# Transformer block: two gated FFNs around attention and gated delta-rule mixing

A Trainium2 kernel in Tile, and a series of changes to it. Each change is traced through the code, then its result is given.

The kernel runs a feed-forward network, a mixing stage with attention and a gated delta-rule branch, and a second feed-forward network over 256 tokens and 2048 features. Weight matmuls use float32r operands split into a high and a low part, and `seven` replaces eight block products by seven on its fast pairs. Weights stream from HBM through `load`, `begin`, `split` and `prepare` into a `ready` queue that `take_weights` pops, and every take calls `tick`, which releases jobs queued by `after`. PSUM is divided into four `acc` and four `core` banks, and most SBUF work tiles come from the 22-slot `h` tag and the 8-slot `w` tag. Tile orders engines by data and slot dependencies, and `issue_after` adds queue-order edges on one engine.

## The inputs

The reference program's inputs, by name, type and shape:

~~~text
x: float32 [1, 256, 2048]
ffn1_norm: float32 [1, 2048]
ffn1_w_gate: float32 [1, 2048, 5504]
ffn1_w_up: float32 [1, 2048, 5504]
ffn1_w_down: float32 [1, 5504, 2048]
mix_norm: float32 [1, 2048]
w_in: float32 [1, 2048, 11280]
gdn_conv: float32 [1, 4, 3072]
gdn_A_log: float32 [1, 8]
gdn_dt_bias: float32 [1, 8]
gdn_out_norm: float32 [1, 128]
att_q_norm: float32 [1, 128]
att_k_norm: float32 [1, 128]
att_rel_bias: float32 [1, 8, 320]
w_branch_gdn: float32 [1, 1024, 2048]
w_branch_att: float32 [1, 1024, 2048]
w_out: float32 [1, 2048, 2048]
ffn2_norm: float32 [1, 2048]
ffn2_w_gate: float32 [1, 2048, 5504]
ffn2_w_up: float32 [1, 2048, 5504]
ffn2_w_down: float32 [1, 5504, 2048]
~~~

## The kernel

This version passes the check below. Parts that the changes do not touch are left out, as marked.

~~~python
from collections import deque
from contextlib import ExitStack
from itertools import chain
import numpy as np
import concourse.bass as bass
import concourse.tile as tile
from concourse import mybir
from concourse._compat import with_exitstack
F32 = mybir.dt.float32
F32R = mybir.dt.float32r
AF = mybir.ActivationFunctionType
ALU = mybir.AluOpType
AX = mybir.AxisListType
P = 128
T = 256
D = 2048
KD = D // P
FF = 5504
KF = FF // P
H = 8
W = H * P
EPS = 1e-6
BIG = 1e30
NB = 22
NH = 2
FAST = (0, 2, 4)
FOUR = (0, 2, 4, 6)
DOWN = (2, 4, 6)
MIX = (0, 2, 4, 6)
SECOND = (1, 3, 0, 2, 4, 5, 6, 7)
DEEP = (2, 3, 5, 6)
LAST = {"1": (1, 3), "2": (1, 3, 4)}
TAIL = {"1": ((0, 1, 2, 3, 4, 5), (0, 1, 5, 3, 4, 2)), "2": ((0, 1, 2, 3, 4, 5), (0, 5, 1, 3, 4, 2))}
APART = (0, 1, 2, 4, 3, 7, 5, 6)
FIRST = (1, 0, 3, 2, 5, 4, 7, 6)
QUAD = {2: (0, 0), 3: (1, 0), 4: (0, 1), 8: (1, 1)}
BY_GROUP = {("1", 1): FAST[:2], ("1", 2): FOUR}
STAND = (3, 4, 6, 7)
GATE = (1, 3, 0, 2, 5, 4, 6, 7)
CHUNKS = ((0, 4), (4, 8), (8, 11))
B32 = 32
ZG = (352, 352, 336)
@with_exitstack
def block_kernel(ctx: ExitStack, tc: tile.TileContext, a: dict, out: bass.AP):
    nc = tc.nc
    PS = bass.MemoryType.PSUM
    cp = ctx.enter_context(tc.tile_pool(name="const", bufs=1))
    hp = ctx.enter_context(tc.tile_pool(name="heap", bufs=NB))
    tp = ctx.enter_context(tc.tile_pool(name="tmp", bufs=2))
    sp = ctx.enter_context(tc.tile_pool(name="small", bufs=1))
    dp = ctx.enter_context(tc.tile_pool(name="dram", bufs=1, space=bass.MemoryType.DRAM))
    accp = ctx.enter_context(tc.tile_pool(name="acc", bufs=4, space=PS))
    corep = ctx.enter_context(tc.tile_pool(name="core", bufs=4, space=PS))
    def heap(shape, dt, name):
        return hp.tile(shape, dt, tag="h", name=name)
    def half_tile(shape, dt, name):
        return hp.tile(shape, dt, tag="q", name=name, bufs=NH)
    def acc_bank(name):
        return accp.tile([P, 512], F32, tag="acc", name=name)
    def core_bank(name):
        return corep.tile([P, 512], F32, tag="core", name=name)
    def f32(ap):
        return ap.bitcast(F32)
    vec = cp.tile([P, a["vec"].shape[1]], F32, name="vec")
    nc.sync.dma_start(vec, a["vec"])
    warm = cp.tile([P, 1], F32, name="warm")
    nc.vector.memset(warm, 0.0)
    nc.scalar.activation(warm, warm, AF.Square)
    xT = [heap([P, 8, T], F32, f"xT{b}") for b in range(2)]
    xd = [[dp.tile([P, 512], F32, name=f"xd{d}{t}") for t in range(2)] for d in range(4)]
    def load_x(k, n):
        nc.sync.dma_start(xT[k // 8][:, k % 8 : k % 8 + n, :], a["x"][:, k : k + n, :])
    zero = tp.tile([P, 512], mybir.dt.bfloat16, name="zero", tag="w", bufs=8)
    nc.vector.memset(zero, 0.0)
    idle_bank = core_bank("idle")
    for i in range(12):
        nc.tensor.matmul(idle_bank, zero[:, :P], zero, start=True, stop=True)
    cst = cp.tile([P, 6, P], F32, name="cst")
    ident, upper, lower, m_lo, m_up, ones = (cst[:, i, :] for i in range(6))
    hd = cp.tile([P, 2, H], F32, name="hd")
    vcol = lambda i: vec[:, i : i + 1]
    V_N = (0, KD, 2 * KD)
    V_CONV = 3 * KD
    V_QN, V_KN, V_ON = (V_CONV + 96 + i for i in range(3))
    def rsqrt(dst, v, n, nm):
        s = tp.tile([P, 32], F32, name=f"rs_s{nm}", tag="su", bufs=4)[:, :n]
        r = tp.tile([P, 32], F32, name=f"rs_r{nm}", tag="su", bufs=4)[:, :n]
        nc.scalar.activation(s, v, AF.Sqrt)
        nc.vector.reciprocal(r, s)
        nc.vector.tensor_mul(s, r, r)
        nc.vector.tensor_mul(s, s, v)
        nc.vector.tensor_scalar(s, s, -0.5, 1.5, op0=ALU.mult, op1=ALU.add)
        nc.vector.tensor_mul(dst, r, s)
    later = deque()
    def after(n, fn):
        later.append([n, fn])
    def tick():
        for job in later:
            job[0] -= 1
        while later and later[0][0] <= 0:
            later.popleft()[1]()
    def flush():
        while later:
            later.popleft()[1]()
    def split_to(hi, lo, src):
        nc.scalar.copy(hi, src)
        nc.vector.tensor_sub(lo, src, f32(hi))
    def turn(src, n, name):
        for c0 in range(0, n, 2):
            ps = core_bank(f"{name}_{c0}")
            m = min(2, n - c0)
            for c in range(m):
                for t in range(2):
                    nc.tensor.transpose(
                        ps[:, c * T + t * P : c * T + (t + 1) * P], src(t)[:, (c0 + c) * P : (c0 + c + 1) * P], ident
                    )
            yield c0, m, ps[:, : m * T].rearrange("p (c t) -> p c t", c=m)
    def act_sums(a, s):
        a0, a1, b0, b1 = a
        nc.vector.tensor_add(s[:, 0], a1, b1)
        nc.vector.tensor_sub(s[:, 1], s[:, 0], a0)
        nc.vector.tensor_sub(s[:, 2], a0, a1)
        nc.vector.tensor_sub(s[:, 3], b0, s[:, 1])
    class Xr:
        def __init__(self, nm, wi, fast=()):
            self.nm, self.wi, self.fast = nm, wi, fast
            self.blk, self.half = {}, None
            self.acc = sp.tile([P, 2, 4], F32, name=f"ssq{nm}", tag="ssq", bufs=2)
            self.rn = sp.tile([P, 2], F32, name=f"rn{nm}", tag="rn", bufs=2)
            self.half_rn = sp.tile([P, 2], F32, name=f"rh{nm}", tag="rh", bufs=2)
        def place(self, j):
            if j in self.fast:
                self.blk[j] = heap([P, 2, 8, P], F32R, f"xf{self.nm}_{j}")
            elif self.half is None:
                self.half = heap([P, 2, 2, 4, P], F32R, f"xr{self.nm}_{j}")
                self.blk[j] = self.half[:, 0]
            else:
                self.blk[j], self.half = self.half[:, 1], None
            return self.blk[j]
        def w(self, j, i):
            return vcol(V_N[self.wi] + 2 * j + i)
        def plain(self, j, src, later=None):
            b = self.place(j)
            for i in range(2):
                hi, lo = (b[:, s, 2 * i : 2 * i + 2, :].rearrange("p t x -> p (t x)") for s in range(2))
                nc.scalar.activation(hi, src(i), AF.Copy, scale=self.w(j, i))
                low = lambda i=i, hi=hi, lo=lo: nc.vector.scalar_tensor_tensor(
                    lo, src(i), self.w(j, i), f32(hi), op0=ALU.mult, op1=ALU.subtract
                )
                later.append(low) if later is not None else low()
        def scale(self, j, src, a):
            for i in range(2):
                nc.scalar.activation(
                    a[:, 2 * i : 2 * i + 2, :].rearrange("p t x -> p (t x)"), src(i), AF.Copy, scale=self.w(j, i)
                )
        def more(self, j, src, blocks=slice(4, 8)):
            a, s = (wide(f"x{x}{self.nm}{j}").rearrange("p (b x) -> p b x", x=P) for x in "as")
            self.scale(j, src, a)
            act_sums([a[:, b] for b in range(4)], s)
            for b, v in ((0, a), (4, s)):
                if b >= blocks.start:
                    split_to(self.blk[j][:, 0, b : b + 4], self.blk[j][:, 1, b : b + 4], v)
        def add(self, j, src):
            if j in self.fast:
                self.place(j)
                self.more(j, src, slice(0, 8))
            else:
                self.plain(j, src)
        def turn(self, g, xs):
            for c0, m, ps in turn(lambda t: xs[t], 4, f"xt{self.nm}{g}"):
                self.add(2 * g + c0 // 2, lambda i: ps[:, i, :])
        def square(self, g, xs, room=None):
            for t in range(2):
                sq = wide(f"sq{self.nm}_{g}{t}") if room is None else room[:, t]
                nc.scalar.activation(sq, xs[t], AF.Square, accum_out=self.acc[:, t, g : g + 1])
        def finish(self):
            v = sp.tile([P, 2], F32, name=f"nv{self.nm}", tag="nv", bufs=2)
            nc.vector.reduce_sum(v, self.acc, axis=AX.X)
            nc.vector.tensor_scalar(v, v, 1.0 / D, EPS, op0=ALU.mult, op1=ALU.add)
            rsqrt(self.rn, v, 2, f"n{self.nm}")
            if self.fast:
                nc.vector.tensor_scalar_mul(self.half_rn, self.rn, 0.5)
                nc.scalar.activation(warm, self.rn[:, 0:1], AF.Silu)
        def sums_of(self, j, i):
            return [self.blk[j][:, s, i] for s in range(2)]
# ... lines 186 to 191 left out
            def make(j):
                a, s = (wide(f"m{x}{self.nm}{j}").rearrange("p (b x) -> p b x", x=P) for x in "as")
                nc.vector.tensor_add(a, f32(self.blk[j][:, 0]), f32(self.blk[j][:, 1]))
                act_sums([a[:, b] for b in range(4)], s)
                split_to(sums[j][:, 0], sums[j][:, 1], s)
# ... lines 197 to 199 left out
        def st(self, k, t):
            return self.sums_of(k // 2, 2 * (k % 2) + t)
    def quads(blk):
        return lambda k, t: [blk[k // 4][:, k % 4, s, t * P : (t + 1) * P] for s in range(2)]
    def t_pieces(src, c0, nt, k0, k1, order=None):
        for k in order or range(k0, k1, 2):
            e = min(k + 2, k1)
            yield src[c0 : c0 + nt, :, k * P : e * P].rearrange("c p x -> p c x"), nt, e - k
    def n_pieces(src, n, kt):
        per = 1024 // n
        for k in range(0, kt, per):
            e = min(k + per, kt)
            yield src[:, k * n : e * n], n, e - k
    FG = [(c, min(4, KF - c)) for c in range(0, KF, 4)]
    def fast_pairs(f, i):
        if f == "1" and i == 0:
            return ()
        if (f, i) in BY_GROUP:
            return BY_GROUP[f, i]
        return FOUR if i + (f == "1") and any(a0 <= i < a0 + 2 for a0, _ in CHUNKS) else FAST
    def pairs_of(f, i):
        return range(KD // 2) if i else FIRST if f == "1" else SECOND
    def down_pairs(f, a1):
        return DEEP if a1 < len(FG) else LAST[f]
    def down_order(f, a1, d):
        if a1 == len(FG):
            return TAIL[f][d // 2]
        return range(KD // 2) if d else APART
# ... lines 228 to 244 left out
    def twos(pieces):
        for p in pieces:
            yield False, (p, next(pieces))
    def sevens(one, two, fast=DOWN, pairs=range(KD // 2)):
        for j, pieces in zip(pairs, zip(one, two)):
            yield j in fast, pieces
    def mixing():
# ... lines 252 to 271 left out
        for d in (0, 2):
            yield from sevens(*(t_pieces(a["wo"], 4 * (d + i), 4, 0, KD) for i in range(2)))
    weights = enumerate(plan())
    loaded, ready = deque(), deque()
    PREP, LOAD = 5, 2
    depth = [LOAD]
    def by_k(w, k):
        return w.rearrange("p (c k x) -> p c k x", k=2, x=P)[:, :, k, :]
    def load():
        i, (fast, pieces) = next(weights, (None, (None, None)))
        if pieces is None:
            return
        raw = heap([P, 2, 1024], F32, f"raw{i}")
        if 0 < i < 4:
            load_x(2 * FIRST[i], 2)
        for at, (src, n, kk) in enumerate(pieces):
            if i < 2:
                for k in range(kk):
                    nc.sync.dma_start(by_k(raw[:, at], k), src[:, :, k * P : (k + 1) * P])
            elif len(src.shape) == 3:
                nc.sync.dma_start(raw[:, at, : n * kk * P].rearrange("p (c x) -> p c x", c=n), src)
            else:
                nc.sync.dma_start(raw[:, at, : n * kk], src)
        if 3 < i < len(FIRST):
            load_x(2 * FIRST[i], 2)
        if i == 2:
            nc.sync.dma_start(ident, a["cst"][:, 0])
        if i == 9:
            nc.sync.dma_start(cst[:, 1:], a["cst"][:, 1:])
        loaded.append((i, fast, pieces, raw))
    def begin():
        while len(loaded) < 1 + depth[0] and len(loaded) < left[0]:
            load()
        left[0] -= 1
        with ExitStack() as order:
            for ins in copied:
                order.enter_context(tc.issue_after(ins))
            if loaded[0][0] - 1 in range(1, 8):
                order.enter_context(tc.issue_after(casts[loaded[0][0] - 1].ins))
            split(*loaded.popleft())
            copied.clear()
    def split(i, fast, pieces, raw):
        if i in (2, 3, 5, 6, 7, 8):
            j = FIRST[i if i < 4 else i - 1]
            xr1.plain(j, pair_of_x(j), lows)
        if not fast:
            out = []
            ms = [n * kk * (P if len(src.shape) == 3 else 1) for src, n, kk in pieces]
            cuts = [(slice(0, 2), ms[0])] if ms[0] == ms[1] else [(slice(at, at + 1), m) for at, m in enumerate(ms)]
            hl = [heap([P, 2, 1024], F32R, f"w{x}{i}") for x in "hl"]
            if i < 4:
                cuts = [(slice(at, at + 1), m) for at, m in enumerate(ms)]
            todo = [tuple(w[:, at, :m] for w in (*hl, raw)) for at, m in cuts]
            if i < 2:
                todo = [tuple(by_k(w[:, at], k) for w in (*hl, raw)) for at in range(2) for k in range(2)]
            for hi, _, src in todo:
                casts[i] = nc.scalar.copy(hi, src)
            for at, (src, n, kk) in enumerate(pieces):
                if len(src.shape) == 3:
                    n *= P
                    cols = [w[:, at, : ms[at]].rearrange("p (c k x) -> p c k x", k=kk, x=P) for w in hl]
                    cols = [[w[:, :, j, :] for j in range(kk)] for w in cols]
                else:
                    cols = [[w[:, at, j * n : (j + 1) * n] for j in range(kk)] for w in hl]
                out.append((1, (*cols, n), i))
            begun.append((todo, out))
            return
        tiled = len(pieces[0][0].shape) == 3
        n = pieces[0][1] * (P if tiled else 1)
        s = heap([P, 4, n], F32, f"s{i}")
        w1 = heap([P, 2, 2 * n], F32R, f"w{i}")
        w2 = half_tile([P, 2, n], F32R, f"v{i}")
        def by_row(w):
            if tiled:
                return w.rearrange("p b (c k x) -> p b k c x", k=2, x=P)
            return w.rearrange("p b (k n) -> p b k n", k=2)
        col = lambda w: w.rearrange("p (c x) -> p c x", x=P) if tiled else w
        R = by_row(raw[:, :, : 2 * n])
        S = s.rearrange("p b (c x) -> p b c x", x=P) if tiled else s
        nc.vector.tensor_sub(S[:, 0:2], R[:, 1], R[:, :, 0])
        nc.vector.tensor_add(S[:, 2], S[:, 1], R[:, 0, 0])
        nc.vector.tensor_sub(S[:, 3], R[:, 0, 1], S[:, 2])
        parts = [(w1[:, 0], w1[:, 1], raw[:, 0, : 2 * n]), (col(w2[:, 0]), col(w2[:, 1]), R[:, 1, 1])]
        for hi, lo, src in parts:
            nc.scalar.copy(hi, src)
        sh, sl = (heap([P, 4, n], F32R, f"s{x}{i}") for x in "hl")
        casts[i] = nc.scalar.copy(sh, s)
        parts.append((sh, sl, s))
        k = by_row(w1)
        w11, w21 = ([k[:, s, b] for s in range(2)] for b in range(2))
        t1, t3, t2, t4 = ((sh[:, b], sl[:, b]) for b in range(4))
        w22 = (w2[:, 0], w2[:, 1])
        prods = ((1, 0, w11), (2, 2, w21), (6, 5, t2), (7, 6, t3), (4, 3, t4), (5, 4, t1), (3, 7, w22))
        if i == 8:
            prods = [prods[at] for at in (0, 2, 3, 5, 1, 4, 6)]
        begun.append((parts, [(4, prods, i)]))
    begun, casts, subs, lows, copied = deque(), {}, {}, deque(), []
    taken = [0]
    def prepare():
        if not begun or (taken[0] and left[0]):
            begin()
        if len(begun) == 1 and taken[0] and left[0]:
            begin()
        todo, out = begun.popleft()
        for hi, lo, src in todo:
            last = subs[out[0][2]] = nc.vector.tensor_sub(lo, src, f32(hi))
        if lows:
            with tc.issue_after(last.ins):
                while lows:
                    lows.popleft()()
        ready.extend(out)
    left = [sum(1 for _ in plan())]
    def take_weights():
        tick()
        while sum(c for c, *_ in ready) <= min(PREP, taken[0]) and (left[0] or begun):
            prepare()
        taken[0] += 1
        _, piece, now[0] = ready.popleft()
        return piece
    now = [0]
    def behind_next():
        order = ExitStack()
        for found in (casts, subs):
            if now[0] + 1 in found:
                order.enter_context(tc.issue_after(found[now[0] + 1].ins))
        return order
    def run(gen):
        for _ in gen:
            pass
    def weave(core, fill):
        while True:
            with behind_next():
                n = next(core, None)
            if n is None:
                return
            for _ in range(n):
                next(fill, None)
    def product(dst, act, wt, start, stop):
        (ah, al), (wh, wl) = act, wt
        dst = dst[:, : int(np.prod(wh.shape[1:]))]
        if len(wh.shape) == 3:
            dst = dst.rearrange("p (c x) -> p c x", x=P)
        nc.tensor.matmul(dst, ah, wh, start=start, stop=False)
        nc.tensor.matmul(dst, ah, wl, start=False, stop=False)
        return nc.tensor.matmul(dst, al, wh, start=False, stop=stop)
    def gemm(pss, kt, st, n):
        run(gemm_steps(pss, kt, st, n))
    def gemm_steps(pss, kt, st, n):
        k = 0
        while k < kt:
            wh, wl, m = take_weights()
            assert m == n, (m, n)
            for w in zip(wh, wl):
                for t in range(2):
                    product(pss[t], st(k, t), w, k == 0, k == kt - 1)
                k += 1
            if k < kt:
                yield
    def pair(name):
        return [acc_bank(f"{name}{t}") for t in range(2)]
    def wide(name, n=512):
        return tp.tile([P, 512], F32, name=name, tag="w", bufs=8)[:, :n]
    def seven(nm, n, fast, act, jobs=(), feed=None, pairs=range(KD // 2), out=None, base=None, kt=KD, late=None, acc=(1, 2, 3, 4)):
# ... lines 435 to 439 left out
        banks = {}
        def add(b, act, wt):
            if b not in banks:
                banks[b] = (acc_bank if b in (QUAD if late else acc) else core_bank)(f"p{nm}_{b}")[:, :n]
            done[b] += 1
            last = product(banks[b], act, wt, done[b] == 1, done[b] == size[b])
            if out and b in out and done[b] == size[b]:
                e = wide(f"e{nm}_{b}", n)
                nc.scalar.copy(e, banks[b])
                spare[b] = e
            return last
        ev, spare = {}, {}
        idle, last = 0, None
        for at_pair, j in enumerate(pairs):
# ... lines 454 to 459 left out
            else:
                for s in range(2):
                    wh, wl, _ = take_weights()
                    if feed and s == 0:
                        with ExitStack() as order:
                            if last:
                                order.enter_context(tc.issue_after(last.ins))
                            feed(at_pair)
                    final = late if at_pair == len(pairs) - 1 else None
                    kw = list(enumerate(zip(wh, wl)))
                    if not final:
                        for k, w in kw:
                            with ExitStack() as order:
                                if feed and at_pair < 2 and last:
                                    order.enter_context(tc.issue_after(last.ins))
                                for t in range(2):
                                    last = add((2, 4, 3, 8)[2 * s + t], act(j, 2 * k + t), w)
                        if nm == "wo2" and s == 0 and at_pair == len(pairs) - 1:
                            for b in (2, 4):
                                nc.vector.tensor_add(ev[b], banks[b], ev[b])
                    elif s == 0:
                        for k, w in kw:
                            for t in range(2):
                                add((2, 4)[t], act(j, 2 * k + t), w)
                        for b in (2, 4):
                            nc.vector.tensor_add(ev[b], banks[b], ev[b])
                        final[0](ev)
                    else:
                        for t, b in enumerate((3, 8)):
                            final[1 + t](ev)
                            for k, w in kw:
                                add(b, act(j, 2 * k + t), w)
                            nc.vector.tensor_add(ev[b], banks[b], ev[b])
                    idle += 1
                    if idle > 3 and jobs and j > max(fast, default=-1):
                        jobs.popleft()()
                    while at_pair == KD // 2 - 1 and s == 1 and jobs:
                        jobs.popleft()()
            if fast and j == fast[-1]:
                idle = 1
                g0, u0, g1, u1 = (wide(f"e{nm}_{x}", n) for x in range(4))
                nc.scalar.copy(g0, banks[1])
                nc.vector.tensor_add(u0, banks[6], g0)
                nc.vector.tensor_add(g1, banks[7], u0)
                nc.vector.tensor_add(u1, banks[5], g1)
                nc.vector.tensor_add(u0, banks[5], u0)
                ev = {2: g0, 3: u0, 4: g1, 8: u1}
                if base:
                    for b, x in base.items():
                        nc.vector.tensor_add(ev[b], x, ev[b])
        if out:
            for b, put in out.items():
                put(ev[b])
                put(spare[b])
            return None
        if not fast:
            return banks
        for b in () if late else (3, 8) if nm == "wo2" else (2, 3, 4, 8):
            nc.vector.tensor_add(ev[b], banks[b], ev[b])
        return ev
    def gate_up(nm, f, i, xr, jobs, feed):
        c, m = FG[i]
        n, fast = m * P, fast_pairs(f, i)
        acc = (1, 2, 3, 8) if f == "2" and i == 0 else (1, 2, 3, 4)
        src = seven(f"f{nm}_{c}", n, fast, xr.sums_of, jobs, feed, pairs_of(f, i), acc=acc)
        if not fast:
            banks = src
            src = {b: wide(f"e{nm}_{c}_{b}", n) for b in QUAD}
            for b in QUAD:
                (nc.scalar.copy if b % 4 else nc.vector.tensor_copy)(src[b], banks[b])
            feed(8)
        gs = [src[b] for b in (2, 4)]
        us = [src[b] for b in (3, 8)]
        def gated():
            for t in range(2):
                nc.scalar.activation(gs[t], src[(2, 4)[t]], AF.Silu, scale=xr.rn[:, t : t + 1])
            for t in range(2):
                nc.vector.scalar_tensor_tensor(
                    us[t], src[(3, 8)[t]], xr.half_rn[:, t : t + 1], gs[t], op0=ALU.mult, op1=ALU.mult
                )
        if fast:
            gated()
        else:
            after(4, gated)
        return us
    def bank_sums(ps, more, nm):
        s = wide(f"s{nm}").rearrange("p (b x) -> p b x", x=P)
        b = ps.rearrange("p c (t x) -> p (c t) x", x=P)
        nc.scalar.copy(s[:, 2], b[:, 1])
        act_sums([b[:, 0], s[:, 2], b[:, 2], b[:, 3]], s)
        split_to(more[:, 0], more[:, 1], s)
    def residual(d, nm):
        xs = heap([P, 4, 512], F32, f"res{nm}_{d}")
        base = {}
        for i, (b, (dd, t)) in enumerate(QUAD.items()):
            nc.sync.dma_start(xs[:, i], xd[d + dd][t])
            base[b] = xs[:, i]
        return base
    def by_group(ev):
        return [[ev[b] for b, (g, _) in QUAD.items() if g == dd] for dd in range(2)]
    def ffn(nm, xr, nxt, feed):
        f = "1" if nxt else "2"
        jobs = deque()
        def hidden(hb, us, m, c0, more):
            for c, mm, ps in turn(lambda t: us[t][:, c0 * P :], min(2, m - c0), f"{hb.name}_{c0}"):
                dst = hb[:, c0 : c0 + mm]
                split_to(dst[:, :, 0, :], dst[:, :, 1, :], ps)
                if more is not None:
                    bank_sums(ps, more, f"{hb.name}_{c0}")
        for a0, a1 in CHUNKS:
            hid, fast, sums, half = [], down_pairs(f, a1), {}, None
# ... lines 571 to 586 left out
            act = quads(hid)
            block = lambda j, b: act(2 * j + b // 2, b % 2) if b < 4 else [sums[j][:, s, b - 4] for s in range(2)]
            kt = sum(FG[a1 - 1]) - FG[a0][0]
            for d in (0,) if last else (0, 2):
                out = {
                    b: lambda e, dst=xd[d + dd][t]: nc.gpsimd.dma_start(dst, e, accum_op=ALU.add)
                    for b, (dd, t) in QUAD.items()
                }
                seven(f"d{nm}_{a0}{d}", 512, fast, block, pairs=down_order(f, a1, d), out=out, kt=kt)
            if not last:
                continue
            xs, done = {}, nxt.turn if nxt else store
            def again():
                xs.update(enumerate(by_group(residual(0, f"d{nm}"))))
                for d in range(2):
                    nxt and nxt.square(d, xs[d], heap([P, 2, 512], F32, f"sq{nm}{d}"))
            def near(ev):
                if nxt:
                    xs[2] = [ev[b] for b in (2, 4)]
                    put(xs[2], 2)
                    nxt.square(2, xs[2])
                    after(3, lambda: done(2, xs[2]))
                else:
                    done(2, [ev[b] for b in (2, 4)])
            after(6, again)
            late = [lambda ev: done(0, xs[0]), lambda ev: done(1, xs[1]), near]
            base = residual(2, f"d{nm}")
            ev = seven(f"d{nm}_{a0}2", 512, fast, block, pairs=down_order(f, a1, 2), base=base, kt=kt, late=late)
            (norm if nxt else lambda nxt, d, xs: store(d, xs))(nxt, 3, [ev[b] for b in (3, 8)])
    def put(xs, d):
        for t in range(2):
            nc.sync.dma_start(xd[d][t], xs[t])
    def norm(nxt, d, xs):
        put(xs, d)
        nxt.square(d, xs)
        after(3, lambda: nxt.turn(d, xs))
    def store(d, xs):
        room = heap([P, 4, T], F32, f"y{d}")
        if d == 3:
            halves = [core_bank(f"yt{d}{t}") for t in range(2)]
            for t, ps in enumerate(halves):
                for c in range(4):
                    nc.tensor.transpose(ps[:, c * P : (c + 1) * P], xs[t][:, c * P : (c + 1) * P], ident)
                ps = ps.rearrange("p (c x) -> p c x", c=4)
                ts = slice(t * P, (t + 1) * P)
                (nc.vector.tensor_copy if t else nc.scalar.copy)(room[:, :, ts], ps)
                nc.sync.dma_start(out[:, 4 * d : 4 * d + 4, ts], room[:, :, ts])
            return
        for c0, m, ps in turn(lambda t: xs[t], 4, f"yt{d}"):
            y = room[:, c0 : c0 + m]
            if c0:
                nc.vector.tensor_copy(y, ps)
            else:
                nc.scalar.copy(y, ps)
            nc.sync.dma_start(out[:, 4 * d + c0 : 4 * d + c0 + m, :], y)
    def attention_project(xr, ab):
        nat = {nm: heap([P, 2, H, P], F32, f"att_{nm}") for nm in "qkv"}
        flat = nat["v"].rearrange("p t h d -> p t (h d)")
        c0 = 0
        for g, n in enumerate(ZG):
            pss = pair(f"pav{g}")
            gemm(pss, KD, xr.st, n)
            if g == 0:
                xr.finish()
            if g == 1:
                act = xr.more_again(MIX)
            m = min(n, W - c0)
            for t in range(2):
                sc = xr.rn[:, t : t + 1]
                nc.scalar.activation(flat[:, t, c0 : c0 + m], pss[t][:, :m], AF.Copy, scale=sc)
                if m < n:
                    nc.scalar.activation(
                        ab[:, :, t, :], pss[t][:, m:n].rearrange("p (i h) -> p i h", i=2), AF.Copy, scale=sc
                    )
            c0 += n
# ... lines 662 to 669 left out
    def attention(nat, ob):
# ... lines 671 to 673 left out
        ss = sp.tile([P, 2, 2, H], F32, name="att_ss")
# ... lines 675 to 681 left out
        v = sp.tile([P, 2, 2, H], F32, name="att_v")
        nc.vector.tensor_scalar(v, ss, 1.0 / P, EPS, op0=ALU.mult, op1=ALU.add)
        r = sp.tile([P, 2, 2, H], F32, name="att_r")
# ... lines 685 to 687 left out
        qk = sp.tile([P, 1], F32, name="att_qk")
# ... lines 689 to 714 left out
        def scores(i, t, h0):
# ... lines 716 to 725 left out
            mx = sp.tile([P, hn], F32, name=f"mx{i}", tag="mx", bufs=3)
            nc.vector.tensor_reduce(mx, s, axis=AX.X, op=ALU.max, negate=True)
            den = sp.tile([P, hn], F32, name=f"den{i}", tag="den", bufs=3)
# ... lines 729 to 731 left out
        def turn(i, t, h0):
            hn, den = 4 // (t + 1), dens[i]
            s = scr[:, i % 2].rearrange("p (h k) -> p h k", h=hn)
            nc.vector.reciprocal(den, den)
            for j in range(hn):
                nc.vector.tensor_scalar_mul(s[:, j, :], s[:, j, :], den[:, j : j + 1])
            pt = core_bank(f"apt{i}")
            for j in range(4):
                nc.tensor.transpose(pt[:, j * P : (j + 1) * P], scr[:, i % 2, j * P : (j + 1) * P], ident)
            nc.scalar.copy(scr[:, 2 + i % 2], pt)
        def values(i, t, h0):
            hn = 4 // (t + 1)
            pT = scr[:, 2 + i % 2].rearrange("p (h a k) -> p h a k", h=hn, k=P)
            po = core_bank(f"ao{i}")
            for j in range(hn):
                for b in range(t + 1):
                    nc.tensor.matmul(
                        po[:, j * P : (j + 1) * P], vn[:, b, h0 + j, :], pT[:, j, b, :], start=(b == 0), stop=(b == t)
                    )
            dst = ob[h0 // 4][:, h0 % 4 : h0 % 4 + hn, :, t * P : (t + 1) * P]
            split_to(dst[:, :, 0, :], dst[:, :, 1, :], po[:, 0 : hn * P].rearrange("p (h k) -> p h k", h=hn))
        n = len(groups)
        for i in range(n + 2):
# ... lines 755 to 757 left out
            yield 2
    def gdn_project(xr, blk, act):
        def convolve(i, hh, s):
            b = blk["qkv"[i]]
# ... lines 762 to 791 left out
    def small(nm):
        return sp.tile([P, 2, H], F32, name=f"gs_{nm}")
    def gdn_decay(ab, dec):
# ... lines 795 to 811 left out
        al = sp.tile([P, H], F32, name="gs_al")
# ... lines 813 to 824 left out
        G = small("G")
        nc.vector.tensor_copy(G.rearrange("p t h -> p (t h)"), pG[:, 0 : 2 * H])
        eL = sp.tile([P, H], F32, name="gs_eL")
# ... lines 828 to 833 left out
        GT = sp.tile([16, P], F32, name="gdn_GT")
        nc.vector.tensor_copy(GT, pT[0:16, 0:P])
        gd = dp.tile([16, P], F32, name="gdn_G")
        nc.sync.dma_start(gd, GT)
        dec.update(beta=beta, G=G, eG=eG, eL=eL, gd=gd)
    def gdn_core(blk, dec, res):
        QT, KT, VT = blk["q"], blk["k"], blk["v"]
# ... lines 841 to 844 left out
        ss = sp.tile([P, 2, 2, H], F32, name="gdn_ss")
# ... lines 846 to 908 left out
        A = units(E1)
        Dp = dg.rearrange("p (j a u) -> p j a u", a=2, u=2 * H)
        L = lw.rearrange("p (j i) -> p j i", i=B32)
# ... lines 912 to 921 left out
        def packed(n):
            pk[n] = heap([P, 2, H, P], F32, f"gdn_pk{n}")
            nc.gpsimd.memset(pk[n], 0.0)
            for lo, hi in halves(n):
                nc.gpsimd.tensor_copy(pk[n][hi, 0, :, lo], A[hi, tiles[0], lo])
                nc.gpsimd.tensor_copy(pk[n][lo, 0, :, hi], A[hi, tiles[1], lo])
# ... lines 928 to 943 left out
        def block(b, us):
            return ls[b, 1].rearrange("p (c a u) -> p u a c", a=2, u=2 * H)[:, us]
        R = ls[:, 2].rearrange("p (u c) -> p u c", c=64)
        Q = ls[:, 3].rearrange("p (u c) -> p u c", c=64)
# ... lines 948 to 993 left out
        S = QT[:, :, 0:P]
# ... lines 995 to 1050 left out
    def z_project(xr, res, acts):
        z = heap([P, 2, H, P], F32, "gdn_z")
        for g in range(2):
# ... lines 1054 to 1062 left out
            yield
        res.append(z)
    def gdn_out(o, ro, z, oa):
        for t in range(2):
            for hh in range(2):
                for j in range(4):
# ... lines 1069 to 1071 left out
                    )
                ps = core_bank(f"pot{t}{hh}")
                for j in range(4):
                    nc.tensor.transpose(ps[:, j * P : (j + 1) * P], o[:, t, 4 * hh + j], ident)
                src = ps.rearrange("p (h k) -> p h k", h=4)
                dst = oa[hh][:, :, :, t * P : (t + 1) * P]
                nc.scalar.activation(dst[:, :, 0, :], src, AF.Copy, scale=vcol(V_ON))
                nc.vector.scalar_tensor_tensor(
                    dst[:, :, 1, :], src, vcol(V_ON), f32(dst[:, :, 0, :]), op0=ALU.mult, op1=ALU.subtract
                )
                yield 1
    xr1 = Xr("1", 0, FOUR)
    def stand(k4):
        xs = [wide(f"xs{k4}{t}") for t in range(2)]
        for t in range(2):
            ps = (acc_bank if t and k4 % 2 else core_bank)(f"xs{k4}{t}")
            for j in range(4):
                k = 4 * k4 + j
                nc.tensor.transpose(ps[:, j * P : (j + 1) * P], xT[k // 8][:, k % 8, t * P : (t + 1) * P], ident)
            copied.append((nc.vector.tensor_copy if t and k4 % 2 else nc.scalar.copy)(xs[t], ps).ins)
        xr1.square(k4, xs)
        put(xs, k4)
    pair_of_x = lambda j: lambda i: xT[j // 4][:, (2 * j) % 8 + i, :]
    load_x(2 * FIRST[0], 2)
    load()
    load()
    xr1.plain(FIRST[0], pair_of_x(FIRST[0]))
    def more(s):
        xr1.more(FIRST[s], pair_of_x(FIRST[s]))
    def feed(s):
        if s == 0:
            with tc.issue_after(casts[0].ins):
                xr1.plain(FIRST[1], pair_of_x(FIRST[1]))
        if s == 8:
            nc.sync.dma_start(hd, a["hd"].partition_broadcast(P))
            after(2, lambda: more(7))
            after(4, xr1.finish)
            return
        if s > 1 and FIRST[s - 1] in xr1.fast:
            with tc.issue_after(casts[s + 1].ins):
                more(s - 1)
        for k4 in range(4):
            if s == STAND[k4]:
                stand(k4)
    xr2 = Xr("2", 1)
    ffn("1", xr1, xr2, feed)
    ob = [heap([P, 4, 2, T], F32R, f"ob{i}") for i in range(2)]
    ab = sp.tile([P, 2, 2, H], F32, name="gdn_ab")
    nat, act = attention_project(xr2, ab)
    blk = {}
    fill = gdn_project(xr2, blk, act)
    next(fill)
    dec = {}
    weave(chain(gdn_decay(ab, dec), attention(nat, ob)), fill)
# ... lines 1126 to 1128 left out
    def branch_att():
        depth[0] = LOAD - 1
        G1.extend(heap([P, D], F32, f"gate1{t}") for t in range(2))
        for d in range(4):
            pss = pair(f"pwb{d}")
            yield from gemm_steps(pss, H, quads(ob), 512)
            with behind_next():
                for t in range(2):
                    nc.scalar.copy(G1[t][:, 512 * d : 512 * (d + 1)], pss[t])
            yield
        depth[0] = LOAD
    def gate_att(ds):
        for d in ds:
            pss = pair(f"pg1{d}")
            yield from gemm_steps(pss, KD, xr2.st, 512)
            for t in range(2):
                cs = slice(512 * d, 512 * (d + 1))
                s = wide(f"gt{d}{t}")
                nc.scalar.activation(s, pss[t], AF.Sigmoid, scale=xr2.rn[:, t : t + 1])
                nc.vector.tensor_mul(G1[t][:, cs], G1[t][:, cs], s)
            yield
    def gate_gdn(act):
        G0.extend(heap([P, D], F32, f"gate0{t}") for t in range(2))
        for d in (0, 2):
            ev = seven(f"g0{d}", 512, MIX, act, pairs=GATE)
            for b, (dd, t) in QUAD.items():
                nc.scalar.activation(
                    G0[t][:, 512 * (d + dd) : 512 * (d + dd + 1)], ev[b], AF.Sigmoid, scale=xr2.rn[:, t : t + 1]
                )
# ... lines 1158 to 1165 left out
    def merged(d):
        mg.append(heap([P, 4, 2, T], F32R, f"mg{d}"))
        for c0, m, ps in turn(lambda t: G1[t][:, 512 * d : 512 * (d + 1)], 4, f"mt{d}"):
            dst = mg[d][:, c0 : c0 + m]
            split_to(dst[:, :, 0, :], dst[:, :, 1, :], ps)
            j = 2 * d + c0 // 2
            if j in DOWN:
                bank_sums(ps, ms[j], f"mg{j}")
# ... lines 1174 to 1192 left out
_ORDER = ["x", "vec", "cst", "xid", "hd", "bias", "wg1", "wu1", "wd1", "wa", "wv", "wc", "wgt", "wbr", "wo", "wg2", "wu2", "wd2"]
def _tiles_t(w):
    k, c = w.shape
    return np.ascontiguousarray(
        w.reshape(k // P, P, c // P, P).transpose(2, 1, 0, 3).reshape(c // P, P, k)
    )
def _tiles_n(w, n):
    k, c = w.shape
    return np.ascontiguousarray(
        w.reshape(k // P, P, c // n, n).transpose(2, 1, 0, 3).reshape(c // n, P, (k // P) * n)
    )
# ... lines 1204 to 1247 left out
def kernel(**inputs):
# ... lines 1249 to 1253 left out
    for name in _ORDER:
        args[name] = nc.dram_tensor(name, m[name].shape, mybir.dt.from_np(m[name].dtype), kind="ExternalInput").ap()
    out = nc.dram_tensor("y", (P, KD, T), F32, kind="ExternalOutput").ap()
# ... lines 1257 to 1262 left out
~~~

## The check

Each version is built for the chip and then run in the instruction-level simulator with its race detector on. The run must end, and the outputs must be finite and agree with the reference within bounds. A version can fail by a data race (a PSUM bank conflict among them), a semaphore race, a deadlock, NaN or inf, wrong values, a read of memory that it has not written, or a refusal by the build. The simulator fills memory that was never written with NaN and refuses most reads of bytes that still belong to an earlier tile. Tile gives a tile its slot at its first write; tiles of one tag take their slots in the order in which the code first writes them, while other ready work may be reordered; a deadlock over slots is found when the kernel is built.

## Change 1, to the kernel above

This one passes the check and is taken as given; some later changes start from it.

~~~diff
--- before.py
+++ after.py
@@ -487,6 +487,19 @@
                     else:
                         for t, b in enumerate((3, 8)):
                             final[1 + t](ev)
+                            if b == 8 and len(final) > 3:
+                                cols = lambda w, x: [h[:, 2 * x : 2 * x + 2] for h in w]
+                                for k, w in kw:
+                                    product(banks[b][:, :T], act(j, 2 * k + t), cols(w, 0), False, k == 1)
+                                nc.vector.tensor_add(ev[b], banks[b], ev[b])
+                                final[3](0, 0, 4, ev)
+                                rest = core_bank("rest")[:, :T]
+                                for k, w in kw:
+                                    product(rest, act(j, 2 * k + t), cols(w, 1), k == 0, k == 1)
+                                final[3](1, 0, 2, ev)
+                                nc.vector.tensor_add(ev[b][:, T:], rest, ev[b][:, T:])
+                                final[3](1, 2, 2, ev)
+                                continue
                             for k, w in kw:
                                 add(b, act(j, 2 * k + t), w)
                             nc.vector.tensor_add(ev[b], banks[b], ev[b])
@@ -620,18 +633,18 @@
         put(xs, d)
         nxt.square(d, xs)
         after(3, lambda: nxt.turn(d, xs))
+    last_room = []
+    def ends(t, n, m, xs):
+        if not last_room:
+            last_room.append(heap([P, 4, T], F32, "y3"))
+        ps = core_bank(f"yt3{t}{n}")[:, : m * P]
+        for c in range(m):
+            nc.tensor.transpose(ps[:, c * P : (c + 1) * P], xs[:, (n + c) * P : (n + c + 1) * P], ident)
+        y = last_room[0][:, n : n + m, t * P : (t + 1) * P]
+        (nc.vector.tensor_copy if n else nc.scalar.copy)(y, ps.rearrange("p (c x) -> p c x", c=m))
+        nc.sync.dma_start(out[:, 12 + n : 12 + n + m, t * P : (t + 1) * P], y)
     def store(d, xs):
         room = heap([P, 4, T], F32, f"y{d}")
-        if d == 3:
-            halves = [core_bank(f"yt{d}{t}") for t in range(2)]
-            for t, ps in enumerate(halves):
-                for c in range(4):
-                    nc.tensor.transpose(ps[:, c * P : (c + 1) * P], xs[t][:, c * P : (c + 1) * P], ident)
-                ps = ps.rearrange("p (c x) -> p c x", c=4)
-                ts = slice(t * P, (t + 1) * P)
-                (nc.vector.tensor_copy if t else nc.scalar.copy)(room[:, :, ts], ps)
-                nc.sync.dma_start(out[:, 4 * d : 4 * d + 4, ts], room[:, :, ts])
-            return
         for c0, m, ps in turn(lambda t: xs[t], 4, f"yt{d}"):
             y = room[:, c0 : c0 + m]
             if c0:
~~~

## Change 2, on top of change 1

This one passes the check and is taken as given; some later changes start from it.

~~~diff
--- before.py
+++ after.py
@@ -34,7 +34,7 @@
 APART = (0, 1, 2, 4, 3, 7, 5, 6)
 FIRST = (1, 0, 3, 2, 5, 4, 7, 6)
 QUAD = {2: (0, 0), 3: (1, 0), 4: (0, 1), 8: (1, 1)}
-BY_GROUP = {("1", 1): FAST[:2], ("1", 2): FOUR}
+BY_GROUP = {("1", 1): (0, 4), ("1", 2): FOUR}
 STAND = (3, 4, 6, 7)
 GATE = (1, 3, 0, 2, 5, 4, 6, 7)
 CHUNKS = ((0, 4), (4, 8), (8, 11))
@@ -62,7 +62,7 @@
     def f32(ap):
         return ap.bitcast(F32)
     vec = cp.tile([P, a["vec"].shape[1]], F32, name="vec")
-    nc.sync.dma_start(vec, a["vec"])
+    nc.scalar.dma_start(vec, a["vec"])
     warm = cp.tile([P, 1], F32, name="warm")
     nc.vector.memset(warm, 0.0)
     nc.scalar.activation(warm, warm, AF.Square)
@@ -73,7 +73,7 @@
     zero = tp.tile([P, 512], mybir.dt.bfloat16, name="zero", tag="w", bufs=8)
     nc.vector.memset(zero, 0.0)
     idle_bank = core_bank("idle")
-    for i in range(12):
+    for i in range(9):
         nc.tensor.matmul(idle_bank, zero[:, :P], zero, start=True, stop=True)
     cst = cp.tile([P, 6, P], F32, name="cst")
     ident, upper, lower, m_lo, m_up, ones = (cst[:, i, :] for i in range(6))
@@ -115,12 +115,13 @@
                         ps[:, c * T + t * P : c * T + (t + 1) * P], src(t)[:, (c0 + c) * P : (c0 + c + 1) * P], ident
                     )
             yield c0, m, ps[:, : m * T].rearrange("p (c t) -> p c t", c=m)
-    def act_sums(a, s):
+    def act_sums(a, s, by=None):
         a0, a1, b0, b1 = a
-        nc.vector.tensor_add(s[:, 0], a1, b1)
-        nc.vector.tensor_sub(s[:, 1], s[:, 0], a0)
-        nc.vector.tensor_sub(s[:, 2], a0, a1)
-        nc.vector.tensor_sub(s[:, 3], b0, s[:, 1])
+        by = by or nc.vector
+        by.tensor_add(s[:, 0], a1, b1)
+        by.tensor_sub(s[:, 1], s[:, 0], a0)
+        by.tensor_sub(s[:, 2], a0, a1)
+        by.tensor_sub(s[:, 3], b0, s[:, 1])
     class Xr:
         def __init__(self, nm, wi, fast=()):
             self.nm, self.wi, self.fast = nm, wi, fast
@@ -140,14 +141,18 @@
         def w(self, j, i):
             return vcol(V_N[self.wi] + 2 * j + i)
         def plain(self, j, src, later=None):
+            for _ in self.plain_steps(j, src, later):
+                pass
+        def plain_steps(self, j, src, later=None):
             b = self.place(j)
             for i in range(2):
                 hi, lo = (b[:, s, 2 * i : 2 * i + 2, :].rearrange("p t x -> p (t x)") for s in range(2))
-                nc.scalar.activation(hi, src(i), AF.Copy, scale=self.w(j, i))
+                high = nc.scalar.activation(hi, src(i), AF.Copy, scale=self.w(j, i))
                 low = lambda i=i, hi=hi, lo=lo: nc.vector.scalar_tensor_tensor(
                     lo, src(i), self.w(j, i), f32(hi), op0=ALU.mult, op1=ALU.subtract
                 )
                 later.append(low) if later is not None else low()
+                yield high
         def scale(self, j, src, a):
             for i in range(2):
                 nc.scalar.activation(
@@ -156,7 +161,7 @@
         def more(self, j, src, blocks=slice(4, 8)):
             a, s = (wide(f"x{x}{self.nm}{j}").rearrange("p (b x) -> p b x", x=P) for x in "as")
             self.scale(j, src, a)
-            act_sums([a[:, b] for b in range(4)], s)
+            act_sums([a[:, b] for b in range(4)], s, None if blocks.start == 0 else nc.gpsimd)
             for b, v in ((0, a), (4, s)):
                 if b >= blocks.start:
                     split_to(self.blk[j][:, 0, b : b + 4], self.blk[j][:, 1, b : b + 4], v)
@@ -288,6 +293,8 @@
             if i < 2:
                 for k in range(kk):
                     nc.sync.dma_start(by_k(raw[:, at], k), src[:, :, k * P : (k + 1) * P])
+                    if i + at == 0:
+                        load_x(2 * FIRST[0] + k, 1)
             elif len(src.shape) == 3:
                 nc.sync.dma_start(raw[:, at, : n * kk * P].rearrange("p (c x) -> p c x", c=n), src)
             else:
@@ -324,8 +331,18 @@
             todo = [tuple(w[:, at, :m] for w in (*hl, raw)) for at, m in cuts]
             if i < 2:
                 todo = [tuple(by_k(w[:, at], k) for w in (*hl, raw)) for at in range(2) for k in range(2)]
-            for hi, _, src in todo:
-                casts[i] = nc.scalar.copy(hi, src)
+            x_first = xr1.plain_steps(FIRST[0], pair_of_x(FIRST[0])) if i == 0 else iter(())
+            scaled = None
+            for hi, lo, src in todo:
+                with ExitStack() as order:
+                    if scaled:
+                        order.enter_context(tc.issue_after(scaled.ins))
+                    casts[i] = nc.scalar.copy(hi, src)
+                    if i == 0:
+                        nc.vector.tensor_sub(lo, src, f32(hi))
+                scaled = next(x_first, scaled)
+            if i == 0:
+                todo = []
             for at, (src, n, kk) in enumerate(pieces):
                 if len(src.shape) == 3:
                     n *= P
@@ -553,7 +570,7 @@
         if fast:
             gated()
         else:
-            after(4, gated)
+            after(8, gated)
         return us
     def bank_sums(ps, more, nm):
         s = wide(f"s{nm}").rearrange("p (b x) -> p b x", x=P)
@@ -623,9 +640,12 @@
                     done(2, [ev[b] for b in (2, 4)])
             after(6, again)
             late = [lambda ev: done(0, xs[0]), lambda ev: done(1, xs[1]), near]
+            if not nxt:
+                late.append(lambda t, n, m, ev: ends(t, n, m, ev[(3, 8)[t]]))
             base = residual(2, f"d{nm}")
             ev = seven(f"d{nm}_{a0}2", 512, fast, block, pairs=down_order(f, a1, 2), base=base, kt=kt, late=late)
-            (norm if nxt else lambda nxt, d, xs: store(d, xs))(nxt, 3, [ev[b] for b in (3, 8)])
+            if nxt:
+                norm(nxt, 3, [ev[b] for b in (3, 8)])
     def put(xs, d):
         for t in range(2):
             nc.sync.dma_start(xd[d][t], xs[t])
@@ -1105,10 +1125,8 @@
         xr1.square(k4, xs)
         put(xs, k4)
     pair_of_x = lambda j: lambda i: xT[j // 4][:, (2 * j) % 8 + i, :]
-    load_x(2 * FIRST[0], 2)
     load()
     load()
-    xr1.plain(FIRST[0], pair_of_x(FIRST[0]))
     def more(s):
         xr1.more(FIRST[s], pair_of_x(FIRST[s]))
     def feed(s):
~~~

## Change 3, on top of change 1

~~~diff
--- before.py
+++ after.py
@@ -487,19 +487,6 @@
                     else:
                         for t, b in enumerate((3, 8)):
                             final[1 + t](ev)
-                            if b == 8 and len(final) > 3:
-                                cols = lambda w, x: [h[:, 2 * x : 2 * x + 2] for h in w]
-                                for k, w in kw:
-                                    product(banks[b][:, :T], act(j, 2 * k + t), cols(w, 0), False, k == 1)
-                                nc.vector.tensor_add(ev[b], banks[b], ev[b])
-                                final[3](0, 0, 4, ev)
-                                rest = core_bank("rest")[:, :T]
-                                for k, w in kw:
-                                    product(rest, act(j, 2 * k + t), cols(w, 1), k == 0, k == 1)
-                                final[3](1, 0, 2, ev)
-                                nc.vector.tensor_add(ev[b][:, T:], rest, ev[b][:, T:])
-                                final[3](1, 2, 2, ev)
-                                continue
                             for k, w in kw:
                                 add(b, act(j, 2 * k + t), w)
                             nc.vector.tensor_add(ev[b], banks[b], ev[b])
@@ -623,9 +610,12 @@
                     done(2, [ev[b] for b in (2, 4)])
             after(6, again)
             late = [lambda ev: done(0, xs[0]), lambda ev: done(1, xs[1]), near]
+            if not nxt:
+                late.append(lambda t, n, m, ev: ends(t, n, m, ev[(3, 8)[t]]))
             base = residual(2, f"d{nm}")
             ev = seven(f"d{nm}_{a0}2", 512, fast, block, pairs=down_order(f, a1, 2), base=base, kt=kt, late=late)
-            (norm if nxt else lambda nxt, d, xs: store(d, xs))(nxt, 3, [ev[b] for b in (3, 8)])
+            if nxt:
+                norm(nxt, 3, [ev[b] for b in (3, 8)])
     def put(xs, d):
         for t in range(2):
             nc.sync.dma_start(xd[d][t], xs[t])
~~~

The change removes the column-half branch from `seven`, appends a fourth entry calling `ends` to `late` when `nxt` is absent, and keeps only the `norm` call after the last `seven`. Two things are to be checked: whether bank 8's last products all reach `ev[8]` through the remaining `add` loop, and whether every column of `out[:, 12:16]` is written by a call of `ends` or `store`.

In the last pair with `s == 1`, the loop over `(3, 8)` reaches `b` = 8 with `t` = 1. `add(b, act(j, 2 * k + t), w)` runs for both values of k over all 512 columns, and `nc.vector.tensor_add(ev[b], banks[b], ev[b])` follows. Bank 8's last products therefore all reach `ev[8]`, exactly as bank 3's reach `ev[3]`.

The entries of `late` are called as `final[0](ev)` and `final[1 + t](ev)` with `t` 0 and 1, so only indices 0, 1 and 2 run. Without `nxt` these store groups 0, 1 and 2, which is `out[:, 0:12]`. The lambda around `ends` sits at index 3, and the only lines that indexed `final[3]` are the ones this diff deletes. `ends` has no other caller.

After `seven`, the call that reached `store(3, ...)` is now `if nxt:` with `norm` alone. In the second network `nxt` is absent, so `ev[3]` and `ev[8]` are computed and dropped. No DMA writes chunks 12 to 15 of the output for any token, and that memory keeps its NaN fill; a chip would leave it unwritten too.

Verdict: it produces NaN or inf.

Result: the version produced NaN or inf.

~~~text
output 0 (1, 256, 2048): relative error nan (under 2e-2 is asked for); farthest at (0, 0, 1536): nan for 105.52267456054688; 131072 of 524288 elements are not finite
~~~

## Change 4, on top of change 2

~~~diff
--- before.py
+++ after.py
@@ -34,8 +34,8 @@
 APART = (0, 1, 2, 4, 3, 7, 5, 6)
 FIRST = (1, 0, 3, 2, 5, 4, 7, 6)
 QUAD = {2: (0, 0), 3: (1, 0), 4: (0, 1), 8: (1, 1)}
-BY_GROUP = {("1", 1): (0, 4), ("1", 2): FOUR}
-STAND = (3, 4, 6, 7)
+BY_GROUP = {("1", 1): FAST[:2], ("1", 2): FOUR}
+STAND = (3, 4)
 GATE = (1, 3, 0, 2, 5, 4, 6, 7)
 CHUNKS = ((0, 4), (4, 8), (8, 11))
 B32 = 32
@@ -115,13 +115,12 @@
                         ps[:, c * T + t * P : c * T + (t + 1) * P], src(t)[:, (c0 + c) * P : (c0 + c + 1) * P], ident
                     )
             yield c0, m, ps[:, : m * T].rearrange("p (c t) -> p c t", c=m)
-    def act_sums(a, s, by=None):
+    def act_sums(a, s):
         a0, a1, b0, b1 = a
-        by = by or nc.vector
-        by.tensor_add(s[:, 0], a1, b1)
-        by.tensor_sub(s[:, 1], s[:, 0], a0)
-        by.tensor_sub(s[:, 2], a0, a1)
-        by.tensor_sub(s[:, 3], b0, s[:, 1])
+        nc.vector.tensor_add(s[:, 0], a1, b1)
+        nc.vector.tensor_sub(s[:, 1], s[:, 0], a0)
+        nc.vector.tensor_sub(s[:, 2], a0, a1)
+        nc.vector.tensor_sub(s[:, 3], b0, s[:, 1])
     class Xr:
         def __init__(self, nm, wi, fast=()):
             self.nm, self.wi, self.fast = nm, wi, fast
@@ -161,7 +160,7 @@
         def more(self, j, src, blocks=slice(4, 8)):
             a, s = (wide(f"x{x}{self.nm}{j}").rearrange("p (b x) -> p b x", x=P) for x in "as")
             self.scale(j, src, a)
-            act_sums([a[:, b] for b in range(4)], s, None if blocks.start == 0 else nc.gpsimd)
+            act_sums([a[:, b] for b in range(4)], s)
             for b, v in ((0, a), (4, s)):
                 if b >= blocks.start:
                     split_to(self.blk[j][:, 0, b : b + 4], self.blk[j][:, 1, b : b + 4], v)
@@ -570,7 +569,7 @@
         if fast:
             gated()
         else:
-            after(8, gated)
+            after(12, gated)
         return us
     def bank_sums(ps, more, nm):
         s = wide(f"s{nm}").rearrange("p (b x) -> p b x", x=P)
@@ -1117,11 +1116,13 @@
     def stand(k4):
         xs = [wide(f"xs{k4}{t}") for t in range(2)]
         for t in range(2):
-            ps = (acc_bank if t and k4 % 2 else core_bank)(f"xs{k4}{t}")
+            ps = (acc_bank if t and k4 == 1 else core_bank)(f"xs{k4}{t}")
             for j in range(4):
                 k = 4 * k4 + j
                 nc.tensor.transpose(ps[:, j * P : (j + 1) * P], xT[k // 8][:, k % 8, t * P : (t + 1) * P], ident)
-            copied.append((nc.vector.tensor_copy if t and k4 % 2 else nc.scalar.copy)(xs[t], ps).ins)
+            ins = (nc.vector.tensor_copy if t and k4 % 2 else nc.scalar.copy)(xs[t], ps).ins
+            if k4 < 2:
+                copied.append(ins)
         xr1.square(k4, xs)
         put(xs, k4)
     pair_of_x = lambda j: lambda i: xT[j // 4][:, (2 * j) % 8 + i, :]
@@ -1135,13 +1136,13 @@
                 xr1.plain(FIRST[1], pair_of_x(FIRST[1]))
         if s == 8:
             nc.sync.dma_start(hd, a["hd"].partition_broadcast(P))
-            after(2, lambda: more(7))
-            after(4, xr1.finish)
+            for n, job in ((2, lambda: more(7)), (8, lambda: stand(2)), (10, lambda: stand(3)), (11, xr1.finish)):
+                after(n, job)
             return
         if s > 1 and FIRST[s - 1] in xr1.fast:
             with tc.issue_after(casts[s + 1].ins):
                 more(s - 1)
-        for k4 in range(4):
+        for k4 in range(2):
             if s == STAND[k4]:
                 stand(k4)
     xr2 = Xr("2", 1)
~~~

The change restores `FAST[:2]` for group 1 and VectorE `act_sums`, and defers `stand(2)`, `stand(3)`, `xr1.finish` and `gated` to ticks 8, 10, 11 and 12. Two things are to be checked: whether the eight `w` slots suffice for group 0's `src`, group 1's `e` tiles and the `stand` tiles before `gated`, and whether `core` banks are free when the deferred transposes first write them.

Group 0 leaves four `src` tiles in tag `w`. `later` then holds `more(7)` at 2, `stand(2)` at 8, `stand(3)` at 10, `xr1.finish` at 11 and `gated` at 12. With `FAST[:2]`, pairs 0, 1 and 2 of group 1 make 1 + 2 + 1 = 4 takes, and `j == fast[-1]` writes `g0, u0, g1, u1` there. `stand(2)` follows in the plain pairs, with four `src` and four `e` tiles in the eight slots. Its copy into `xs[0]` needs a ninth.

No slot can return. The `src` tiles wait for `gated`, and the `e` tiles become the inputs of group 1's own `gated()`; both read `xr.rn`. `finish` writes `rn` from `self.acc`, whose columns 2 and 3 come from `xr1.square` in the two deferred stands, which read `xs`. The circle closes.

For `core`, the evacuation empties banks 5, 6 and 7, and group 1's last addition empties 8. The test `k4 == 1` sends all four deferred banks to `core`, so the transposes can fill it. Their copies wait for `w`, the four banks stay held, and `hidden` finds none.

Verdict: it deadlocks.

Result: the version deadlocked.

~~~text
DeadlockException: Deadlock detected!
Tile xs20_690 (needed by I-697, InstTensorCopy from kernel.py::1123) is waiting for a slot of tag 'w' of pool 'tmp' (bufs=8); all of that tag's slots are held by e1_0_2_545, e1_0_3_546, e1_0_4_547, e1_0_8_548, ef1_4_0_655, ef1_4_1_656, ef1_4_2_657, ef1_4_3_658.
Tile hid1_0_554_2_0_795 (needed by I-796, InstMatmult from kernel.py::114) is waiting for a slot of tag 'core' of pool 'core' (bufs=4); all of that tag's slots are held by xs20_692, xs21_698, xs30_750, xs31_756.
[cut]
~~~

## Change 5, on top of change 2

~~~diff
--- before.py
+++ after.py
@@ -115,13 +115,12 @@
                         ps[:, c * T + t * P : c * T + (t + 1) * P], src(t)[:, (c0 + c) * P : (c0 + c + 1) * P], ident
                     )
             yield c0, m, ps[:, : m * T].rearrange("p (c t) -> p c t", c=m)
-    def act_sums(a, s, by=None):
+    def act_sums(a, s):
         a0, a1, b0, b1 = a
-        by = by or nc.vector
-        by.tensor_add(s[:, 0], a1, b1)
-        by.tensor_sub(s[:, 1], s[:, 0], a0)
-        by.tensor_sub(s[:, 2], a0, a1)
-        by.tensor_sub(s[:, 3], b0, s[:, 1])
+        nc.vector.tensor_add(s[:, 0], a1, b1)
+        nc.vector.tensor_sub(s[:, 1], s[:, 0], a0)
+        nc.vector.tensor_sub(s[:, 2], a0, a1)
+        nc.vector.tensor_sub(s[:, 3], b0, s[:, 1])
     class Xr:
         def __init__(self, nm, wi, fast=()):
             self.nm, self.wi, self.fast = nm, wi, fast
@@ -161,7 +160,7 @@
         def more(self, j, src, blocks=slice(4, 8)):
             a, s = (wide(f"x{x}{self.nm}{j}").rearrange("p (b x) -> p b x", x=P) for x in "as")
             self.scale(j, src, a)
-            act_sums([a[:, b] for b in range(4)], s, None if blocks.start == 0 else nc.gpsimd)
+            act_sums([a[:, b] for b in range(4)], s)
             for b, v in ((0, a), (4, s)):
                 if b >= blocks.start:
                     split_to(self.blk[j][:, 0, b : b + 4], self.blk[j][:, 1, b : b + 4], v)
@@ -313,6 +312,8 @@
         with ExitStack() as order:
             for ins in copied:
                 order.enter_context(tc.issue_after(ins))
+            if loaded[0][0] in (11, 12, 13):
+                order.enter_context(tc.issue_after(freed[3]))
             if loaded[0][0] - 1 in range(1, 8):
                 order.enter_context(tc.issue_after(casts[loaded[0][0] - 1].ins))
             split(*loaded.popleft())
@@ -382,7 +383,7 @@
         if i == 8:
             prods = [prods[at] for at in (0, 2, 3, 5, 1, 4, 6)]
         begun.append((parts, [(4, prods, i)]))
-    begun, casts, subs, lows, copied = deque(), {}, {}, deque(), []
+    begun, casts, subs, lows, copied, freed = deque(), {}, {}, deque(), [], {}
     taken = [0]
     def prepare():
         if not begun or (taken[0] and left[0]):
@@ -390,8 +391,11 @@
         if len(begun) == 1 and taken[0] and left[0]:
             begin()
         todo, out = begun.popleft()
-        for hi, lo, src in todo:
-            last = subs[out[0][2]] = nc.vector.tensor_sub(lo, src, f32(hi))
+        with ExitStack() as order:
+            if out[0][2] in (10, 11):
+                order.enter_context(tc.issue_after(freed[8]))
+            for hi, lo, src in todo:
+                last = subs[out[0][2]] = nc.vector.tensor_sub(lo, src, f32(hi))
         if lows:
             with tc.issue_after(last.ins):
                 while lows:
@@ -556,7 +560,7 @@
             banks = src
             src = {b: wide(f"e{nm}_{c}_{b}", n) for b in QUAD}
             for b in QUAD:
-                (nc.scalar.copy if b % 4 else nc.vector.tensor_copy)(src[b], banks[b])
+                freed[b] = (nc.scalar.copy if b % 4 else nc.vector.tensor_copy)(src[b], banks[b]).ins
             feed(8)
         gs = [src[b] for b in (2, 4)]
         us = [src[b] for b in (3, 8)]
@@ -570,7 +574,7 @@
         if fast:
             gated()
         else:
-            after(8, gated)
+            after(4, gated)
         return us
     def bank_sums(ps, more, nm):
         s = wide(f"s{nm}").rearrange("p (b x) -> p b x", x=P)
@@ -1136,7 +1140,10 @@
         if s == 8:
             nc.sync.dma_start(hd, a["hd"].partition_broadcast(P))
             after(2, lambda: more(7))
-            after(4, xr1.finish)
+            def finish():
+                with tc.issue_after(freed[3]):
+                    xr1.finish()
+            after(4, finish)
             return
         if s > 1 and FIRST[s - 1] in xr1.fast:
             with tc.issue_after(casts[s + 1].ins):
~~~

The change returns `act_sums` to VectorE, runs `gated` after four ticks, and records group 0's bank copies in `freed` to queue later casts, subtractions and `xr1.finish` behind them. Two things are to be checked: whether `freed[3]` and `freed[8]` are set before `begin` and `prepare` look them up, and whether the added `issue_after` edges form no cycle with slot waits or data dependencies.

The loop over `QUAD` sets every `freed[b]` after group 0's sixteen takes and before `feed(8)`. `take_weights` refills while the ready cost is at most 5, and `prepare` keeps one item in `begun`. At the sixteenth take it begins item 10 and readies item 9, leaving cost 6: four for item 8, two for item 9. The seventeenth take, in group 1, refills nothing. The eighteenth begins item 11 and pops item 10, so both keys exist at the first lookups.

`freed[3]` is a ScalarE copy and `freed[8]` a VectorE copy, since 8 % 4 is 0. They wait for group 0's products, which use items 0 to 7, and for `w` slots of `stand` and `more` tiles whose readers are all traced earlier. The held work is casts of items 11 to 13, subtractions of items 10 and 11, and `finish`; none of it feeds group 0's products or these two copies, so the edges close no circle. `gated` pops right after `finish` at count 4, ahead of pair 4's evacuation, and four `src` plus four `e` tiles fit the eight `w` slots.

Verdict: it passes the check.

Result: the version passed the check.

## Change 6, on top of change 2

~~~diff
--- before.py
+++ after.py
@@ -34,7 +34,7 @@
 APART = (0, 1, 2, 4, 3, 7, 5, 6)
 FIRST = (1, 0, 3, 2, 5, 4, 7, 6)
 QUAD = {2: (0, 0), 3: (1, 0), 4: (0, 1), 8: (1, 1)}
-BY_GROUP = {("1", 1): (0, 4), ("1", 2): FOUR}
+BY_GROUP = {("1", 1): FAST[:2], ("1", 2): FOUR}
 STAND = (3, 4, 6, 7)
 GATE = (1, 3, 0, 2, 5, 4, 6, 7)
 CHUNKS = ((0, 4), (4, 8), (8, 11))
@@ -115,13 +115,12 @@
                         ps[:, c * T + t * P : c * T + (t + 1) * P], src(t)[:, (c0 + c) * P : (c0 + c + 1) * P], ident
                     )
             yield c0, m, ps[:, : m * T].rearrange("p (c t) -> p c t", c=m)
-    def act_sums(a, s, by=None):
+    def act_sums(a, s):
         a0, a1, b0, b1 = a
-        by = by or nc.vector
-        by.tensor_add(s[:, 0], a1, b1)
-        by.tensor_sub(s[:, 1], s[:, 0], a0)
-        by.tensor_sub(s[:, 2], a0, a1)
-        by.tensor_sub(s[:, 3], b0, s[:, 1])
+        nc.vector.tensor_add(s[:, 0], a1, b1)
+        nc.vector.tensor_sub(s[:, 1], s[:, 0], a0)
+        nc.vector.tensor_sub(s[:, 2], a0, a1)
+        nc.vector.tensor_sub(s[:, 3], b0, s[:, 1])
     class Xr:
         def __init__(self, nm, wi, fast=()):
             self.nm, self.wi, self.fast = nm, wi, fast
@@ -161,7 +160,7 @@
         def more(self, j, src, blocks=slice(4, 8)):
             a, s = (wide(f"x{x}{self.nm}{j}").rearrange("p (b x) -> p b x", x=P) for x in "as")
             self.scale(j, src, a)
-            act_sums([a[:, b] for b in range(4)], s, None if blocks.start == 0 else nc.gpsimd)
+            act_sums([a[:, b] for b in range(4)], s)
             for b, v in ((0, a), (4, s)):
                 if b >= blocks.start:
                     split_to(self.blk[j][:, 0, b : b + 4], self.blk[j][:, 1, b : b + 4], v)
@@ -570,7 +569,7 @@
         if fast:
             gated()
         else:
-            after(8, gated)
+            after(4, gated)
         return us
     def bank_sums(ps, more, nm):
         s = wide(f"s{nm}").rearrange("p (b x) -> p b x", x=P)
~~~

The change returns group 1's fast pairs to `FAST[:2]`, puts all `act_sums` work back on VectorE, and runs group 0's `gated` after four ticks instead of eight. Two things are to be checked: whether `xr1.finish` writes `rn` and `half_rn` before `gated` reads them, and whether group 0's `src` tiles and `more(7)` leave enough `w` slots for the `e` tiles evacuated after pair 2.

`STAND` is (3, 4, 6, 7), so all four `stand` calls, and with them every `xr1.square` into `self.acc`, are traced inside group 0. `feed(8)` then queues `more(7)` at 2 and `xr1.finish` at 4, and `after(4, gated)` comes behind them. `tick` pops from the front, so at the fourth tick `finish` runs first and `gated` second. `finish` writes `rn` through `rsqrt` and `half_rn` through `tensor_scalar_mul`; `gated` reads both afterwards, and Tile orders those reads behind the writes.

Group 1's fast pairs are `FAST[:2]` = (0, 2). Pair 0 makes one take, pair 1 two and pair 2 one, and each take calls `tick` before it pops, so `gated` is traced before pair 2's products and its evacuation. Tag `w` then holds four `src` tiles and two of `more(7)`, six of eight. The two end with `split_to` into `self.blk[6]`, which is already placed, and `gated` writes `gs` and `us` in place. None of these waits for an `e` tile, so the four `e` tiles bring the count to eight at most.

Verdict: it passes the check.

Result: the version passed the check.
